# A change to a kernel

A Trainium2 kernel in Tile. Each change is traced through the code before it is run; then its result is given, and at the end why.

## The inputs

From the reference program:

~~~python
D_MODEL = 1024
BATCH = 1
SEQ = 1024
DEPTH = 1
CHUNK = 64
Q_BLOCK = 128
HEAD_DIM = 64
N_HEADS_SB = 8
N_HEADS_FOX = 8
D_SB = N_HEADS_SB * HEAD_DIM
D_FOX = N_HEADS_FOX * HEAD_DIM
N_BRANCH = 2
IN_SIZES = (D_SB, D_SB, D_SB, D_SB,
            D_FOX, D_FOX, D_FOX, D_FOX,
            N_HEADS_FOX,
            N_BRANCH * D_MODEL)
D_IN = sum(IN_SIZES)
EPS = 1e-6
NEG_BIG = -1e30
kernel_name = "hybrid_stickbreaking_fox_gated_block"
_drawn_inputs = setup_inputs
def setup_inputs(seed: int = 0) -> dict:
    key = jax.random.key(seed)
    ks = jax.random.split(key, 12)
    f32 = jnp.float32
    d = D_MODEL
    x = jax.random.normal(ks[0], (BATCH, SEQ, d), f32)
    c = jax.random.normal(ks[1], (BATCH, d), f32)
    w_ada = jax.random.normal(ks[2], (DEPTH, d, 3 * d), f32) * (0.5 * d ** -0.5)
    b_ada = 0.02 * jax.random.normal(ks[3], (DEPTH, 3 * d), f32)
    norm_g = 1.0 + 0.02 * jax.random.normal(ks[4], (DEPTH, d), f32)
    w_in = jax.random.normal(ks[5], (DEPTH, d, D_IN), f32) * d ** -0.5
    b_forget = jax.random.uniform(ks[6], (DEPTH, N_HEADS_FOX), f32, 1.0, 4.0)
    w_o_sb = jax.random.normal(ks[7], (DEPTH, D_SB, d), f32) * D_SB ** -0.5
    w_o_fox = jax.random.normal(ks[8], (DEPTH, D_FOX, d), f32) * D_FOX ** -0.5
    b_gate = 0.02 * jax.random.normal(ks[9], (DEPTH, N_BRANCH * d), f32)
    w_out = jax.random.normal(ks[10], (DEPTH, d, d), f32) * d ** -0.5
    final_g = 1.0 + 0.02 * jax.random.normal(ks[11], (d,), f32)
    return {"x": x, "c": c, "w_ada": w_ada, "b_ada": b_ada, "norm_g": norm_g,
            "w_in": w_in, "b_forget": b_forget, "w_o_sb": w_o_sb, "w_o_fox": w_o_fox,
            "b_gate": b_gate, "w_out": w_out, "final_g": final_g}
def setup_inputs(seed=0):
    import zlib
    import numpy as np
    out = dict(_drawn_inputs(seed))
    spreads = {}
    factors = {'b_ada': 3.693, 'norm_g': 6.929, 'b_gate': 8.0, 'final_g': 2.826}
    for name, (base, spread) in spreads.items():
        noise = np.random.default_rng([zlib.crc32(name.encode()), seed]).standard_normal(out[name].shape)
        drawn = base * np.exp(spread * noise) if base else spread * noise
        out[name] = __import__('jax').numpy.asarray(drawn.astype(out[name].dtype))
    for name, factor in factors.items():
        out[name] = (out[name] * factor).astype(out[name].dtype)
    return out
~~~

## The kernel

This version passes the check below.

~~~python
from contextlib import ExitStack
import concourse.bass as bass
import concourse.tile as tile
from concourse import mybir
from concourse.masks import make_identity
from concourse._compat import with_exitstack
F32 = mybir.dt.float32
F32R = mybir.dt.float32r
AF = mybir.ActivationFunctionType
ALU = mybir.AluOpType
PSUM = bass.MemoryType.PSUM
DRAM = bass.MemoryType.DRAM
P = 128
S = 1024
D = 1024
HD = 64
KB = D // P
TB = S // P
NEG_BIG = -1e30
EPS = 1e-6
QA, KA, VA, ZA, QB, KBCOL, VB, ZB = (512 * i for i in range(8))
FCOL = 4096
GCOL = 4104
@with_exitstack
def tile_hybrid_block(ctx, tc, x, c, w_ada, b_ada, norm_g, w_in, b_forget,
                      w_o_sb, w_o_fox, b_gate, w_out, final_g, out):
    nc = tc.nc
    x2 = x[0]
    out2 = out[0]
    wada = w_ada[0]
    win = w_in[0].rearrange("(kb p) n -> p kb n", p=P)
    wout = w_out[0]
    const = ctx.enter_context(tc.tile_pool(name="const", bufs=1))
    ps_z = ctx.enter_context(tc.tile_pool(name="ps_z", bufs=2, space=PSUM))
    ps_acc = ctx.enter_context(tc.tile_pool(name="ps_acc", bufs=2, space=PSUM))
    ps_tp = ctx.enter_context(tc.tile_pool(name="ps_tp", bufs=1, space=PSUM))
    ps_pv = ctx.enter_context(tc.tile_pool(name="ps_pv", bufs=1, space=PSUM))
    dram = ctx.enter_context(tc.tile_pool(name="dram", bufs=1, space=DRAM))
    zd = [dram.tile([P, S], F32, name=f"zd{i}") for i in range(8)]
    gd = [dram.tile([P, S], F32, name=f"gd{i}") for i in range(16)]
    yd = [dram.tile([P, S], F32, name=f"yd{i}") for i in range(8)]
    fd = dram.tile([8, S], F32, name="fd")
    gated = dram.tile([1, D], F32, name="gated")
    nc.scalar.preload_act_table_set("natural_log_exp_and_others")
    ident = const.tile([P, P], F32, name="ident")
    make_identity(nc, ident)
    ones = const.tile([P, 1], F32, name="ones")
    nc.vector.memset(ones, 1.0)
    rows = const.tile([56, P], F32, name="rows")
    nc.sync.dma_start(rows[0:8, :], c[0].rearrange("(j p) -> j p", p=P))
    nc.sync.dma_start(rows[8:24, :], b_ada[0, 0:2048].rearrange("(j p) -> j p", p=P))
    nc.sync.dma_start(rows[24:32, :], norm_g[0].rearrange("(j p) -> j p", p=P))
    nc.sync.dma_start(rows[32:48, :], b_gate[0].rearrange("(j p) -> j p", p=P))
    bfg = const.tile([8, 1], F32, name="bfg")
    nc.sync.dma_start(bfg, b_forget[0].rearrange("(h o) -> h o", o=1))
    cols = const.tile([P, 48], F32, name="cols")
    pt = ps_tp.tile([P, 512], F32, name="tp", tag="tp")
    nc.tensor.transpose(pt[:, :48], rows[:48, :], ident[:48, :48])
    nc.vector.tensor_copy(cols, pt[:, :48])
    cT = cols[:, 0:8]
    b_shift, b_scale = cols[:, 8:16], cols[:, 16:24]
    gT = cols[:, 24:32]
    bg = cols[:, 32:48]
    amul = const.tile([P, KB], F32, name="amul")
    ashf = const.tile([P, KB], F32, name="ashf")
    hpool = ctx.enter_context(tc.tile_pool(name="hpool", bufs=16))
    wpool = ctx.enter_context(tc.tile_pool(name="wpool", bufs=2))
    def h_tile(dt, name):
        return hpool.tile([P, S], dt, name=name, tag="h")
    hhi = [h_tile(F32R, "hhi") for k in range(KB)]
    hlo = [h_tile(F32R, "hlo") for k in range(KB)]
    def load_raw(src, shape, name="wraw"):
        raw = wpool.tile(shape, F32, name=name, tag="wraw", bufs=3)
        nc.sync.dma_start(raw, src)
        return raw
    def split(hi, lo, raw, pool=False):
        nc.scalar.copy(hi, raw)
        (nc.gpsimd if pool else nc.vector).tensor_sub(lo, raw, hi)
        return hi, lo
    def load_w(src, shape, pool=False):
        raw = load_raw(src, shape)
        whi = wpool.tile(shape, F32R, name="whi", tag="whi")
        wlo = wpool.tile(shape, F32R, name="wlo", tag="wlo")
        return split(whi, wlo, raw, pool)
    def wcol(col0):
        return win[:, :, col0:col0 + P]
    WSH = [P, KB, P]
    def mm3(ps, w, x, first, last):
        nc.tensor.matmul(ps, w[0], x[0], start=first, stop=False)
        nc.tensor.matmul(ps, w[0], x[1], start=False, stop=False)
        nc.tensor.matmul(ps, w[1], x[0], start=False, stop=last)
    def proj_mm(ps, w, hf, k, first, last):
        t = slice(hf * 512, hf * 512 + 512)
        mm3(ps, (w[0][:, k, :], w[1][:, k, :]), (hhi[k][:, t], hlo[k][:, t]), first, last)
    def newton_rsqrt(pool, r, a, n=1):
        u = pool.tile([P, n], F32, name="nwt", tag="nwt", bufs=2)
        nc.vector.tensor_mul(u, r, r)
        nc.vector.tensor_mul(u, u, a)
        nc.vector.tensor_scalar(u, u, -0.5, 1.5, ALU.mult, ALU.add)
        nc.vector.tensor_mul(r, r, u)
    with tc.tile_pool(name="start", bufs=1) as sp:
        xt = []
        for t in range(TB):
            xx = sp.tile([P, D], F32, name=f"x{t}")
            nc.sync.dma_start(xx, x2[t * P:(t + 1) * P, :])
            xt.append(xx)
        adas = {}
        def load_ada(k):
            ada = sp.tile([P, KB, 2, P], F32, name="ada", tag="ada", bufs=4)
            for j in range(2):
                nc.sync.dma_start(
                    ada[:, :, j, :],
                    wada[:, j * D + k * P: j * D + (k + 1) * P].rearrange("(q p) n -> p q n", p=P))
            adas[k] = ada
        raws = []
        for k, col in enumerate((QA, KA, VA)):
            raws.append(load_raw(wcol(col), WSH))
            load_ada(k)
        xnT = sp.tile([P, KB, S], F32, name="xnT")
        for t0, t1 in ((0, 3), (3, 6), (6, 8)):
            n = t1 - t0
            ssum = sp.tile([P, n], F32, name="ssum", tag="ssum", bufs=2)
            for t in range(t0, t1):
                sq = sp.tile([P, D], mybir.dt.bfloat16, name="sq")
                nc.scalar.activation(sq, xt[t], AF.Square, accum_out=ssum[:, t - t0:t - t0 + 1])
            inv = sp.tile([P, n], F32, name="inv", tag="inv", bufs=2)
            nc.vector.tensor_scalar(ssum, ssum, 1.0 / D, EPS, ALU.mult, ALU.add)
            nc.scalar.activation(inv, ssum, AF.Ln)
            nc.scalar.activation(inv, inv, AF.Exp, scale=-0.5)
            newton_rsqrt(sp, inv, ssum, n)
            for t in range(t0, t1):
                nc.vector.tensor_scalar(xt[t], xt[t], inv[:, t - t0:t - t0 + 1], None, ALU.mult)
                pt = ps_z.tile([P, S], F32, name="z", tag="z")
                for k in range(KB):
                    nc.tensor.transpose(pt[:, k * P:(k + 1) * P], xt[t][:, k * P:(k + 1) * P], ident)
                for b, copy in ((0, nc.vector.tensor_copy), (1, nc.scalar.copy)):
                    copy(xnT[:, 4 * b:4 * b + 4, t * P:(t + 1) * P],
                         pt[:, b * 512:(b + 1) * 512].rearrange("p (a b) -> p a b", a=4))
        first_w = []
        for i, raw in enumerate(raws):
            pool, nm = (wpool, ("whi", "wlo")) if i < 2 else (sp, ("vhi", "vlo"))
            first_w.append(split(pool.tile(WSH, F32R, name=nm[0]), pool.tile(WSH, F32R, name=nm[1]), raw, True))
        def modulate(k):
            if k not in adas:
                load_ada(k)
            ada = adas[k]
            am = sp.tile([P, 2, 2, P], F32, name="am", tag="am", bufs=2)
            for q in range(KB):
                o = am[:, q % 2]
                if q < 2:
                    nc.vector.tensor_scalar(o, ada[:, q], cT[:, q:q + 1], None, ALU.mult)
                else:
                    nc.vector.scalar_tensor_tensor(o, ada[:, q], cT[:, q:q + 1], o, ALU.mult, ALU.add)
            pm = ps_pv.tile([P, 512], F32, name="pv", tag="pv")
            for j in range(2):
                for i in range(2):
                    nc.tensor.matmul(pm[:, j:j + 1], am[:, i, j, :], ones, start=i == 0, stop=i == 1)
            nc.vector.tensor_add(ashf[:, k:k + 1], pm[:, 0:1], b_shift[:, k:k + 1])
            nc.vector.tensor_add(amul[:, k:k + 1], pm[:, 1:2], b_scale[:, k:k + 1])
            nc.vector.scalar_tensor_tensor(amul[:, k:k + 1], amul[:, k:k + 1], 1.0, gT[:, k:k + 1],
                                           ALU.add, ALU.mult)
            h32 = xnT[:, k, :]
            nc.scalar.activation(h32, h32, AF.Identity, bias=ashf[:, k:k + 1], scale=amul[:, k:k + 1])
            split(hhi[k], hlo[k], h32, pool=True)
        za = [ps_z.tile([P, S], F32, name="z", tag="z") for _ in range(2)]
        accs = [[z[:, 0:512], z[:, 512:1024]] for z in za]
        accs.append([ps_acc.tile([P, 512], F32, name="acc", tag="acc") for _ in range(2)])
        for k in range(2):
            modulate(k)
        for k in range(KB):
            if k + 2 < KB:
                modulate(k + 2)
            for w, a in zip(first_w, accs):
                for hf in range(2):
                    proj_mm(a[hf], w, hf, k, k == 0, k == KB - 1)
    class Filler:
        def __init__(self):
            self.units, self.debt = [], 0.0
        def add(self, units):
            self.units += units
        def run(self, steps):
            self.debt += steps
            while self.units and self.debt >= 0.5:
                if next(self.units[0], None) is None:
                    self.units.pop(0)
                else:
                    self.debt -= 1.0
            if not self.units:
                self.debt = 0.0
    filler = Filler()
    at = ctx.enter_context(tc.tile_pool(name="attn", bufs=1, reuse_waits="tile"))
    qs, ks, kx, vv, fb = {}, {}, {}, {}, {}
    def split_rows(dst, src, r, t, scale):
        own, oth = slice(r, r + HD), slice(HD - r, P - r)
        if scale == 1.0:
            nc.scalar.copy(dst[own, t], src[own, :])
            nc.vector.tensor_sub(dst[oth, t], src[own, :], dst[own, t])
        else:
            nc.scalar.activation(dst[own, t], src[own, :], AF.Copy, scale=scale)
            nc.vector.scalar_tensor_tensor(dst[oth, t], src[own, :], scale, dst[own, t],
                                           ALU.mult, ALU.subtract)
    def evac_q(p, hf, ps):
        t = slice(hf * 512, hf * 512 + 512)
        for j in range(2):
            if hf == 0:
                qs[p, j] = at.tile([P, S], F32R, name="qs", tag="qs", bufs=3)
            split_rows(qs[p, j], ps, j * HD, t, HD ** -0.5)
    def evac_k(p, hf, ps):
        t = slice(hf * 512, hf * 512 + 512)
        for j in range(2):
            if hf == 0:
                ks[p, j] = at.tile([P, S], F32R, name="ks", tag="ks", bufs=3)
                kx[p, j] = at.tile([P, S], F32R, name="kx", tag="kx", bufs=3)
            split_rows(ks[p, j], ps, j * HD, t, 1.0)
            nc.gpsimd.dma_start(kx[p, j][0:HD, t], ks[p, j][HD:P, t])
            nc.gpsimd.dma_start(kx[p, j][HD:P, t], ks[p, j][0:HD, t])
    def evac_v(p, hf, ps):
        if hf == 0:
            vv[p] = at.tile([P, TB, 2, P], F32R, name="vv", tag="vv", bufs=2)
        vt = at.tile([P, 512], F32, name="vt", tag="vt", bufs=1)
        nc.scalar.copy(vt, ps)
        pt = ps_tp.tile([P, 512], F32, name="tp", tag="tp")
        for j in range(4):
            nc.tensor.transpose(pt[:, j * P:(j + 1) * P], vt[:, j * P:(j + 1) * P], ident)
        src = pt.rearrange("p (a b d) -> p a b d", a=4, b=2)
        dst = vv[p][:, hf * 4:hf * 4 + 4]
        split(dst[:, :, :, 0:HD], dst[:, :, :, HD:P], src)
    stg = [None]
    def sigmoid(o, z):
        nc.scalar.activation(o, z, AF.Abs)
        nc.scalar.activation(o, o, AF.Exp, scale=-1.0)
        nc.scalar.activation(o, o, AF.Ln, bias=1.0)
        nc.vector.scalar_tensor_tensor(o, z, 0.0, o, ALU.min, ALU.subtract)
        nc.scalar.activation(o, o, AF.Exp)
    def evac_z(p, hf, ps):
        t = slice(hf * 512, hf * 512 + 512)
        if hf == 0:
            stg[0] = at.tile([P, S], F32, name="stg", tag="stg", bufs=1)
        o = stg[0][:, t]
        nc.vector.tensor_copy(o, ps)
        tmp = at.tile([P, 512], F32, name="sgt", tag="vt", bufs=1)
        sigmoid(tmp, o)
        nc.gpsimd.tensor_mul(o, o, tmp)
        if hf == 1:
            nc.sync.dma_start(zd[p], stg[0])
    def evac_g(j, hf, ps):
        t = slice(hf * 512, hf * 512 + 512)
        if hf == 0:
            stg[0] = at.tile([P, S], F32, name="stg", tag="stg", bufs=1)
        o = stg[0][:, t]
        if j < 8:
            tmp = at.tile([P, 512], F32, name="sgt", tag="vt", bufs=1)
            nc.vector.tensor_scalar(tmp, ps, bg[:, j:j + 1], None, ALU.add)
            sigmoid(o, tmp)
        else:
            nc.vector.tensor_scalar(o, ps, bg[:, j:j + 1], None, ALU.add)
        if hf == 1:
            nc.sync.dma_start(gd[j], stg[0])
    def acc_tile():
        return ps_acc.tile([P, 512], F32, name="acc", tag="acc")
    def proj(col0, evac, arg):
        box = []
        def unit(hf):
            if hf == 0:
                box.append(load_w(wcol(col0), WSH))
            ps = acc_tile()
            for k in range(KB):
                proj_mm(ps, box[0], hf, k, k == 0, k == KB - 1)
                yield 1
            evac(arg, hf, ps)
        return [unit(0), unit(1)]
    def qcol(p):
        return (QA if p < 4 else QB) + (p % 4) * P
    def proj_qk(p):
        return proj(qcol(p), evac_q, p) + proj(qcol(p) + 512, evac_k, p)
    def proj_v(p):
        return proj(qcol(p) + 1024, evac_v, p)
    def proj_z(p):
        return proj(qcol(p) + 1536, evac_z, p)
    def proj_g(j):
        return proj(GCOL + j * P, evac_g, j)
    def forget_gates():
        fraw = at.tile([P, KB, 8], F32, name="fraw")
        nc.sync.dma_start(fraw, win[:, :, FCOL:FCOL + 8])
        wf = at.tile([P, KB, 40], F32R, name="wf", tag="pw", bufs=6)
        nc.vector.memset(wf.bitcast(F32), 0.0)
        split(wf[:, :, 0:8], wf[:, :, 32:40], fraw)
        fl = at.tile([8, S], F32, name="fl", tag="fb", bufs=2)
        for hf in range(2):
            t = slice(hf * 512, hf * 512 + 512)
            ps = acc_tile()
            for k in range(KB):
                nc.tensor.matmul(ps[:40], wf[:, k, :], hhi[k][:, t], start=k == 0, stop=False)
                nc.tensor.matmul(ps[:40], wf[:, k, :], hlo[k][:, t], start=False, stop=k == KB - 1)
            f0 = at.tile([8, 512], F32, name="f0", tag="vt", bufs=1)
            nc.scalar.activation(f0, ps[32:40, :], AF.Identity, bias=bfg)
            nc.vector.tensor_add(fl[:, t], ps[0:8, :], f0)
        fa = at.tile([8, S], F32, name="fa", tag="fb", bufs=2)
        nc.scalar.activation(fa, fl, AF.Abs)
        nc.scalar.activation(fa, fa, AF.Exp, scale=-1.0)
        nc.scalar.activation(fa, fa, AF.Ln, bias=1.0)
        nc.vector.scalar_tensor_tensor(fa, fl, 0.0, fa, ALU.min, ALU.subtract)
        nc.vector.tensor_tensor_scan(fl, fa, fa, 0.0, ALU.add, ALU.bypass)
        nc.vector.tensor_scalar(fl, fl, -1.0, None, ALU.mult)
        nc.sync.dma_start(fd, fl)
    def residual_gate():
        acc = at.tile([P, D], F32, name="gacc", tag="fb", bufs=2)
        for k in range(KB):
            ar = load_raw(wada[k * P:(k + 1) * P, 2 * D:3 * D], [P, D])
            if k == 0:
                nc.vector.tensor_scalar(acc, ar, cT[:, 0:1], None, ALU.mult)
            else:
                nc.vector.scalar_tensor_tensor(acc, ar, cT[:, k:k + 1], acc, ALU.mult, ALU.add)
        row = at.tile([1, D], F32, name="grow", tag="fb", bufs=2)
        nc.sync.dma_start(row, b_ada[0:1, 2 * D:3 * D])
        for hf in range(2):
            t = slice(hf * 512, hf * 512 + 512)
            ps = acc_tile()
            nc.tensor.matmul(ps[:1], ones, acc[:, t], start=True, stop=True)
            nc.vector.tensor_add(row[:, t], ps[:1], row[:, t])
        nc.sync.dma_start(gated, row)
    def scores(p, j, i):
        n = (i + 1) * P
        nq = max(n, 256)
        z = ps_z.tile([P, S], F32, name="z", tag="z")
        nch = 1 if nq <= 512 else 2
        w = nq // nch
        tq = slice(i * P, (i + 1) * P)
        for ch in range(nch):
            s = slice(ch * w, ch * w + w)
            o = z[:, ch * 512:ch * 512 + w]
            nc.tensor.matmul(o, qs[p, j][:, tq], ks[p, j][:, s], start=True, stop=False)
            nc.tensor.matmul(o, qs[p, j][:, tq], kx[p, j][:, s], start=False, stop=True)
        if nch == 1:
            return z[:, :n], (lambda tl: tl[:, :n])
        return (z.rearrange("p (a b) -> p a b", a=2)[:, :, :w],
                lambda tl: tl[:, :n].rearrange("p (a b) -> p a b", a=2))
    def block_sb(p, j, i):
        n = (i + 1) * P
        dg = slice(i * P, n)
        z, v3 = scores(p, j, i)
        L = at.tile([P, S], F32, name="pw", tag="pw", bufs=6)
        nc.scalar.activation(v3(L), z, AF.Abs)
        nc.scalar.activation(L[:, :n], L[:, :n], AF.Exp, scale=-1.0)
        nc.scalar.activation(L[:, :n], L[:, :n], AF.Ln, bias=1.0)
        nc.vector.scalar_tensor_tensor(v3(L), z, 0.0, v3(L), ALU.max, ALU.add)
        nc.gpsimd.affine_select(L[:, dg], L[:, dg], [[-1, P]], ALU.is_gt, 0.0, base=0, channel_multiplier=1)
        nc.vector.tensor_tensor_scan(L[:, :n][:, ::-1],
                                     L[:, :n][:, ::-1], L[:, :n][:, ::-1], 0.0, ALU.add, ALU.bypass)
        nc.gpsimd.affine_select(L[:, dg], L[:, dg], [[-1, P]], ALU.is_gt, -NEG_BIG, base=0, channel_multiplier=1)
        nc.vector.tensor_tensor(v3(L), z, v3(L), ALU.subtract)
        nc.scalar.activation(L[:, :n], L[:, :n], AF.Exp)
        return L
    last_exp = [None]
    def block_fox(p, j, i):
        n = (i + 1) * P
        dg = slice(i * P, n)
        z, v3 = scores(p, j, i)
        F = fb[p, j]
        nc.gpsimd.affine_select(F[:, dg], F[:, dg], [[-1, P]], ALU.is_ge, NEG_BIG, base=0, channel_multiplier=1)
        L = at.tile([P, S], F32, name="pw", tag="pw", bufs=6)
        mx = at.tile([P, 1], F32, name="mx", tag="mx", bufs=4)
        nc.vector.tensor_tensor_reduce(v3(L), z, v3(F), 1.0, -3.0e38, ALU.add, ALU.max, mx)
        nc.vector.tensor_scalar(mx, mx, -1.0, None, ALU.mult)
        sm = at.tile([P, 1], F32, name="sm", tag="sm", bufs=4)
        last_exp[0] = nc.scalar.activation(L[:, :n], L[:, :n], AF.Exp, bias=mx, accum_out=sm)
        nc.vector.reciprocal(sm, sm)
        nc.vector.tensor_scalar(L[:, :n], L[:, :n], sm, None, ALU.mult)
        return L
    def pv(p, j, m, w0, w1, steps):
        rows_ = slice(j * HD, (j + 1) * HD)
        tcol = slice(m * 256, (m + 1) * 256)
        y2 = ps_pv.tile([P, 512], F32, name="pv", tag="pv")[:, :256]
        for g in range(m + 1):
            pt = ps_tp.tile([P, 512], F32, name="tp", tag="tp")
            hl = at.tile([P, 2, 512], F32R, name="pt", tag="pt", bufs=4)
            hi, lo = hl[:, 0, :], hl[:, 1, :]
            s0 = 2 * g * P
            if g < m:
                for b in range(2):
                    for a, w in enumerate((w0, w1)):
                        nc.tensor.transpose(pt[:, (2 * b + a) * P:(2 * b + a + 1) * P],
                                            w[:, s0 + b * P:s0 + (b + 1) * P], ident)
                live = slice(0, 512)
                off = (0, 256)
            else:
                nc.gpsimd.memset(hl[:, :, 0:P].bitcast(F32), 0.0)
                nc.tensor.transpose(pt[:, P:2 * P], w1[:, s0 + P:s0 + 2 * P], ident)
                nc.tensor.transpose(pt[:, 2 * P:3 * P], w0[:, s0:s0 + P], ident)
                nc.tensor.transpose(pt[:, 3 * P:4 * P], w1[:, s0:s0 + P], ident)
                live = slice(P, 512)
                off = (256, 0)
            split(hi[:, live], lo[:, live], pt[:, live])
            filler.run(steps)
            for b in range(2):
                v = vv[p][:, 2 * g + b, j, :]
                r = slice(off[b], off[b] + 256)
                nc.tensor.matmul(y2, v, hi[:, r], start=g == 0 and b == 0, stop=False)
                nc.tensor.matmul(y2, v, lo[:, r], start=False, stop=g == m and b == 1)
        tmp = at.tile([HD, 256], F32, name="y2t", tag="y2t", bufs=2)
        nc.scalar.copy(tmp, y2[HD:P, :])
        yt = at.tile([P, 256], F32, name="yT", tag="yT", bufs=2)[rows_, :]
        nc.vector.tensor_add(yt, y2[0:HD, :], tmp)
        if p < 7:
            nc.sync.dma_start(yd[p][rows_, tcol], yt)
        else:
            nc.vector.tensor_mul(yt, yt, zs7[0][rows_, tcol])
            split(yg[7][0][rows_, tcol], yg[7][1][rows_, tcol], yt)
    def attention(p, j, steps, between=None):
        block = block_sb if p < 4 else block_fox
        if p >= 4:
            h = (p - 4) * 2 + j
            fb[p, j] = at.tile([P, S], F32, name="fb", tag="fb", bufs=2)
            nc.sync.dma_start(fb[p, j], fd[h:h + 1, :].to_broadcast((P, S)))
        prev = None
        for m in range(3, -1, -1):
            w1 = block(p, j, 2 * m + 1)
            w0 = block(p, j, 2 * m)
            if prev is not None:
                pv(*prev, steps / 10.0)
            prev = (p, j, m, w0, w1)
            if m == 3:
                filler.run(steps / 10.0)
        pv(*prev, steps / 10.0)
    yg, zs7, mA, merged, g1 = {}, [None], [], [], {}
    def gate_branch(p, hi, lo):
        yr = load_raw(yd[p], [P, S])
        zr = load_raw(zd[p], [P, S])
        nc.vector.tensor_mul(yr, yr, zr)
        yg[p] = split(hi, lo, yr)
    def gate_a():
        for p in range(4):
            gate_branch(p, h_tile(F32R, "yah"), h_tile(F32R, "yal"))
        for n in range(8):
            g = h_tile(F32, "mA")
            nc.sync.dma_start(g, gd[n])
            mA.append(g)
    def gate_b4():
        zs7[0] = at.tile([P, S], F32, name="zs7", tag="qs", bufs=3)
        nc.sync.dma_start(zs7[0], zd[7])
        yg[7] = (at.tile([P, S], F32R, name="y7h", tag="ks", bufs=3),
                 at.tile([P, S], F32R, name="y7l", tag="kx", bufs=3))
        t = at.tile([P, 2, S], F32R, name="y4", tag="vv", bufs=2)
        gate_branch(4, t[:, 0, :], t[:, 1, :])
    def gate_b(p):
        gate_branch(p, at.tile([P, S], F32R, name="ybh", tag="ks", bufs=3),
                    at.tile([P, S], F32R, name="ybl", tag="kx", bufs=3))
    wo = [w_o_sb[0].rearrange("(kb p) n -> p kb n", p=P), w_o_fox[0].rearrange("(kb p) n -> p kb n", p=P)]
    def out_mm(ps, w, n, br, t):
        for k in range(4):
            y = yg[br * 4 + k]
            c0 = slice((n % 2) * P, (n % 2) * P + P)
            mm3(ps, (w[0][:, k, c0], w[1][:, k, c0]), (y[0][:, t], y[1][:, t]), k == 0, k == 3)
            yield 1
    def out_a():
        box = []
        def unit(n, hf):
            if hf == 0 and n % 2 == 0:
                box.append(load_w(wo[0][:, :, n * P:(n + 2) * P], [P, 4, 2 * P]))
            t = slice(hf * 512, hf * 512 + 512)
            ps = acc_tile()
            yield from out_mm(ps, box[-1], n, 0, t)
            nc.vector.tensor_mul(mA[n][:, t], ps, mA[n][:, t])
        return [unit(n, hf) for n in range(8) for hf in range(2)]
    MTAGS = [("pw", 6)] * 6 + [("pt", 4)] * 4 + [("qs", 3)] * 3 + [("fb", 2)] * 2 + [("stg", 1)]
    wsp = []
    def load_wout():
        k = len(wsp)
        raw = load_raw(wout[k * P:(k + 1) * P, :], [P, D])
        wsp.append(split(h_tile(F32R, "woh"), h_tile(F32R, "wol"), raw))
    def out_b():
        for n in range(8):
            if n % 2 == 0:
                w = load_w(wo[1][:, :, n * P:(n + 2) * P], [P, 4, 2 * P])
            g = load_raw(gd[8 + n], [P, S])
            with tc.issue_after(last_exp[0].ins):
                nc.scalar.activation(g, g, AF.Sigmoid)
            hl = []
            for i in range(2):
                tag, nb = MTAGS[2 * n + i]
                hl.append(at.tile([P, S], F32R, name="mrg", tag=tag, bufs=nb))
            ps = ps_z.tile([P, S], F32, name="z", tag="z")
            for hf in range(2):
                t = slice(hf * 512, hf * 512 + 512)
                for _ in out_mm(ps[:, t], w, n, 1, t):
                    pass
                nc.vector.tensor_mul(g[:, t], ps[:, t], g[:, t])
                nc.gpsimd.tensor_add(mA[n][:, t], mA[n][:, t], g[:, t])
                split(hl[0][:, t], hl[1][:, t], mA[n][:, t])
            merged.append(hl)
            for _ in range((1, 1, 1, 1, 1, 0, 1, 2)[n]):
                load_wout()
    for hf in range(2):
        evac_q(0, hf, accs[0][hf])
        evac_k(0, hf, accs[1][hf])
        evac_v(0, hf, accs[2][hf])
    zg = [u for p in range(4) for u in proj_z(p)]
    zg += [u for j in range(8, 16) for u in proj_g(j)]
    zg += [u for p in range(4, 8) for u in proj_z(p)]
    zg += [u for j in range(8) for u in proj_g(j)]
    share = [(4, 2), (3, 2), (2, 1), (2, 1), (2, 1), (2, 1), (1, 0)]
    assert sum(a + b for a, b in share) == 24
    def once(fn, *a):
        fn(*a)
        return
        yield
    for p in range(7):
        n0, n1 = share[p]
        filler.add(proj_v(p + 1) + zg[:2 * n0])
        if p == 2:
            filler.add([once(forget_gates)])
        if p == 3:
            filler.add([once(residual_gate)])
        attention(p, 0, 16 * (1 + n0))
        filler.run(1000)
        filler.add(proj_qk(p + 1) + zg[2 * n0:2 * (n0 + n1)])
        zg = zg[2 * (n0 + n1):]
        attention(p, 1, 16 * (2 + n1))
        filler.run(1000)
    gate_a()
    gate_b4()
    filler.add(out_a())
    attention(7, 0, 26)
    filler.add([once(gate_b, 5)])
    attention(7, 1, 26)
    gate_b(6)
    filler.run(1000)
    out_b()
    gf = at.tile([P, 2, D], F32, name="gf", tag="vv", bufs=2)
    gate, fg = gf[:, 0, :], gf[:, 1, :]
    nc.sync.dma_start(gate, gated.to_broadcast((P, D)))
    nc.sync.dma_start(fg, final_g.rearrange("(o n) -> o n", o=1).to_broadcast((P, D)))
    for t in range(TB):
        tt = slice(t * P, (t + 1) * P)
        xr = load_raw(x2[tt, :], [P, D])
        ps = ps_z.tile([P, D], F32, name="z", tag="z")
        for hf in range(2):
            n = slice(hf * 512, hf * 512 + 512)
            for k in range(KB):
                mm3(ps[:, n], (merged[k][0][:, tt], merged[k][1][:, tt]), (wsp[k][0][:, n], wsp[k][1][:, n]),
                    k == 0, k == KB - 1)
        r = wpool.tile([P, D], F32, name="r", tag="whi")
        nc.vector.tensor_mul(r, ps, gate)
        nc.vector.tensor_add(r, r, xr)
        ssum = at.tile([P, 1], F32, name="ssum", tag="mx", bufs=4)
        nc.scalar.activation(xr, r, AF.Square, accum_out=ssum)
        inv = at.tile([P, 1], F32, name="inv", tag="sm", bufs=4)
        nc.vector.tensor_scalar(ssum, ssum, 1.0 / D, EPS, ALU.mult, ALU.add)
        nc.scalar.activation(inv, ssum, AF.Sqrt)
        nc.vector.reciprocal(inv, inv)
        newton_rsqrt(at, inv, ssum)
        nc.vector.scalar_tensor_tensor(r, r, inv, fg, ALU.mult, ALU.mult)
        nc.sync.dma_start(out2[tt, :], r)
_INS = ['x', 'c', 'w_ada', 'b_ada', 'norm_g', 'w_in', 'b_forget', 'w_o_sb', 'w_o_fox', 'b_gate', 'w_out', 'final_g']
_OUTS = [((1, 1024, 1024), 'float32')]
def kernel(**inputs):
    import numpy as _np
    import concourse.bacc as _bacc
    import concourse.tile as _tile
    from concourse import mybir as _mybir
    from concourse.bass_utils import run_bass_kernel_spmd as _run
    nc = _bacc.Bacc("TRN2", target_bir_lowering=False, num_devices=1)
    arrays, args = {}, []
    for name in _INS:
        a = _np.ascontiguousarray(inputs[name])
        arrays[f"in_{name}_dram"] = a
        args.append(nc.dram_tensor(f"in_{name}_dram", a.shape, _mybir.dt.from_np(a.dtype), kind="ExternalInput").ap())
    for i, (shape, dtype) in enumerate(_OUTS):
        dt = _mybir.dt.from_np(_np.dtype(dtype))
        args.append(nc.dram_tensor(f"out_{i}_dram", shape, dt, kind="ExternalOutput").ap())
    with _tile.TileContext(nc) as tc:
        tile_hybrid_block(tc, *args)
    r = _run(nc, [arrays], core_ids=[0])
    got = tuple(r.results[0][f"out_{i}_dram"] for i in range(len(_OUTS)))
    return got[0]
~~~

## The check

Each version is built for the chip and then run in the instruction-level simulator with its race detector on. The run must end, and the outputs must be finite and agree with the reference within bounds. A version can fail by a data race, a semaphore race, a deadlock, NaN or inf, wrong values, a read of memory that it has not written, or a refusal by the build. The simulator fills memory that was never written with NaN and refuses most reads of bytes that still belong to an earlier tile. Tile gives a tile its slot at its first write; tiles of one tag take their slots in the order in which the code first writes them, while other ready work may be reordered; a deadlock over slots is found when the kernel is built.

## Change 1, to the kernel above

~~~diff
--- before.py
+++ after.py
@@ -36,7 +36,6 @@
     ps_tp = ctx.enter_context(tc.tile_pool(name="ps_tp", bufs=1, space=PSUM))
     ps_pv = ctx.enter_context(tc.tile_pool(name="ps_pv", bufs=1, space=PSUM))
     dram = ctx.enter_context(tc.tile_pool(name="dram", bufs=1, space=DRAM))
-    zd = [dram.tile([P, S], F32, name=f"zd{i}") for i in range(8)]
     gd = [dram.tile([P, S], F32, name=f"gd{i}") for i in range(16)]
     yd = [dram.tile([P, S], F32, name=f"yd{i}") for i in range(8)]
     fd = dram.tile([8, S], F32, name="fd")
@@ -173,20 +172,35 @@
             for w, a in zip(first_w, accs):
                 for hf in range(2):
                     proj_mm(a[hf], w, hf, k, k == 0, k == KB - 1)
+    class Unit:
+        def __init__(self, gen, load=None):
+            self.gen, self.load = gen, load
+        def preload(self):
+            if self.load is not None:
+                self.load()
+                self.load = None
     class Filler:
         def __init__(self):
-            self.units, self.debt = [], 0.0
-        def add(self, units):
-            self.units += units
+            self.units, self.debt, self.last = [], 0.0, None
         def run(self, steps):
             self.debt += steps
-            while self.units and self.debt >= 0.5:
-                if next(self.units[0], None) is None:
+            while self.units and self.debt >= 0.5 and self.last is not False:
+                u = self.units[0]
+                u.preload()
+                for v in self.units[1:3]:
+                    if v.load is not None:
+                        v.preload()
+                        break
+                if next(u.gen, None) is None:
                     self.units.pop(0)
+                    if u is self.last:
+                        self.last = False
                 else:
                     self.debt -= 1.0
-            if not self.units:
-                self.debt = 0.0
+        def finish(self, unit):
+            while unit in self.units:
+                self.run(1.0)
+            self.debt, self.last = 0.0, None
     filler = Filler()
     at = ctx.enter_context(tc.tile_pool(name="attn", bufs=1, reuse_waits="tile"))
     qs, ks, kx, vv, fb = {}, {}, {}, {}, {}
@@ -232,17 +246,16 @@
         nc.scalar.activation(o, o, AF.Ln, bias=1.0)
         nc.vector.scalar_tensor_tensor(o, z, 0.0, o, ALU.min, ALU.subtract)
         nc.scalar.activation(o, o, AF.Exp)
+    zs = {}
     def evac_z(p, hf, ps):
         t = slice(hf * 512, hf * 512 + 512)
         if hf == 0:
-            stg[0] = at.tile([P, S], F32, name="stg", tag="stg", bufs=1)
-        o = stg[0][:, t]
+            zs[p] = at.tile([P, S], F32, name="zs", tag="zs" if p < 7 else "stg", bufs=1)
+        o = zs[p][:, t]
         nc.vector.tensor_copy(o, ps)
         tmp = at.tile([P, 512], F32, name="sgt", tag="vt", bufs=1)
         sigmoid(tmp, o)
         nc.gpsimd.tensor_mul(o, o, tmp)
-        if hf == 1:
-            nc.sync.dma_start(zd[p], stg[0])
     def evac_g(j, hf, ps):
         t = slice(hf * 512, hf * 512 + 512)
         if hf == 0:
@@ -261,14 +274,12 @@
     def proj(col0, evac, arg):
         box = []
         def unit(hf):
-            if hf == 0:
-                box.append(load_w(wcol(col0), WSH))
             ps = acc_tile()
             for k in range(KB):
                 proj_mm(ps, box[0], hf, k, k == 0, k == KB - 1)
                 yield 1
             evac(arg, hf, ps)
-        return [unit(0), unit(1)]
+        return [Unit(unit(0), lambda: box.append(load_w(wcol(col0), WSH))), Unit(unit(1))]
     def qcol(p):
         return (QA if p < 4 else QB) + (p % 4) * P
     def proj_qk(p):
@@ -280,7 +291,7 @@
     def proj_g(j):
         return proj(GCOL + j * P, evac_g, j)
     def forget_gates():
-        fraw = at.tile([P, KB, 8], F32, name="fraw")
+        fraw = at.tile([P, KB, 8], F32, name="fraw", tag="y2t", bufs=2)
         nc.sync.dma_start(fraw, win[:, :, FCOL:FCOL + 8])
         wf = at.tile([P, KB, 40], F32R, name="wf", tag="pw", bufs=6)
         nc.vector.memset(wf.bitcast(F32), 0.0)
@@ -401,10 +412,10 @@
         nc.scalar.copy(tmp, y2[HD:P, :])
         yt = at.tile([P, 256], F32, name="yT", tag="yT", bufs=2)[rows_, :]
         nc.vector.tensor_add(yt, y2[0:HD, :], tmp)
+        nc.gpsimd.tensor_mul(yt, yt, zs[p][rows_, tcol])
         if p < 7:
             nc.sync.dma_start(yd[p][rows_, tcol], yt)
         else:
-            nc.vector.tensor_mul(yt, yt, zs7[0][rows_, tcol])
             split(yg[7][0][rows_, tcol], yg[7][1][rows_, tcol], yt)
     def attention(p, j, steps, between=None):
         block = block_sb if p < 4 else block_fox
@@ -422,12 +433,9 @@
             if m == 3:
                 filler.run(steps / 10.0)
         pv(*prev, steps / 10.0)
-    yg, zs7, mA, merged, g1 = {}, [None], [], [], {}
+    yg, mA, merged = {}, [], []
     def gate_branch(p, hi, lo):
-        yr = load_raw(yd[p], [P, S])
-        zr = load_raw(zd[p], [P, S])
-        nc.vector.tensor_mul(yr, yr, zr)
-        yg[p] = split(hi, lo, yr)
+        yg[p] = split(hi, lo, load_raw(yd[p], [P, S]), p % 2 == 1)
     def gate_a():
         for p in range(4):
             gate_branch(p, h_tile(F32R, "yah"), h_tile(F32R, "yal"))
@@ -436,8 +444,6 @@
             nc.sync.dma_start(g, gd[n])
             mA.append(g)
     def gate_b4():
-        zs7[0] = at.tile([P, S], F32, name="zs7", tag="qs", bufs=3)
-        nc.sync.dma_start(zs7[0], zd[7])
         yg[7] = (at.tile([P, S], F32R, name="y7h", tag="ks", bufs=3),
                  at.tile([P, S], F32R, name="y7l", tag="kx", bufs=3))
         t = at.tile([P, 2, S], F32R, name="y4", tag="vv", bufs=2)
@@ -452,26 +458,31 @@
             c0 = slice((n % 2) * P, (n % 2) * P + P)
             mm3(ps, (w[0][:, k, c0], w[1][:, k, c0]), (y[0][:, t], y[1][:, t]), k == 0, k == 3)
             yield 1
+    def wo_load(br, n):
+        return load_w(wo[br][:, :, n * P:(n + 2) * P], [P, 4, 2 * P])
     def out_a():
         box = []
         def unit(n, hf):
-            if hf == 0 and n % 2 == 0:
-                box.append(load_w(wo[0][:, :, n * P:(n + 2) * P], [P, 4, 2 * P]))
             t = slice(hf * 512, hf * 512 + 512)
             ps = acc_tile()
-            yield from out_mm(ps, box[-1], n, 0, t)
+            yield from out_mm(ps, box[n // 2], n, 0, t)
             nc.vector.tensor_mul(mA[n][:, t], ps, mA[n][:, t])
-        return [unit(n, hf) for n in range(8) for hf in range(2)]
+        def load(n):
+            return lambda: box.append(wo_load(0, n))
+        return [Unit(unit(n, hf), load(n) if hf == 0 and n % 2 == 0 else None) for n in range(8) for hf in range(2)]
     MTAGS = [("pw", 6)] * 6 + [("pt", 4)] * 4 + [("qs", 3)] * 3 + [("fb", 2)] * 2 + [("stg", 1)]
     wsp = []
     def load_wout():
         k = len(wsp)
         raw = load_raw(wout[k * P:(k + 1) * P, :], [P, D])
         wsp.append(split(h_tile(F32R, "woh"), h_tile(F32R, "wol"), raw))
+    wnext = [None]
     def out_b():
         for n in range(8):
             if n % 2 == 0:
-                w = load_w(wo[1][:, :, n * P:(n + 2) * P], [P, 4, 2 * P])
+                w = wnext[0]
+                if n < 6:
+                    wnext[0] = wo_load(1, n + 2)
             g = load_raw(gd[8 + n], [P, S])
             with tc.issue_after(last_exp[0].ins):
                 nc.scalar.activation(g, g, AF.Sigmoid)
@@ -494,36 +505,47 @@
         evac_q(0, hf, accs[0][hf])
         evac_k(0, hf, accs[1][hf])
         evac_v(0, hf, accs[2][hf])
-    zg = [u for p in range(4) for u in proj_z(p)]
-    zg += [u for j in range(8, 16) for u in proj_g(j)]
-    zg += [u for p in range(4, 8) for u in proj_z(p)]
-    zg += [u for j in range(8) for u in proj_g(j)]
-    share = [(4, 2), (3, 2), (2, 1), (2, 1), (2, 1), (2, 1), (1, 0)]
-    assert sum(a + b for a, b in share) == 24
     def once(fn, *a):
-        fn(*a)
-        return
-        yield
+        def gen():
+            fn(*a)
+            return
+            yield
+        return Unit(gen())
+    gs = [proj_g(j) for j in list(range(8, 16)) + list(range(8))]
+    shares = [(2, 1), (2, 1), (2, 1), (2, 1), (1, 1), (0, 1), (0, 1)]
+    plan = {}
     for p in range(7):
-        n0, n1 = share[p]
-        filler.add(proj_v(p + 1) + zg[:2 * n0])
+        n0, n1 = shares[p]
+        a = proj_z(p) + proj_v(p + 1)
+        b = proj_qk(p + 1)
+        for _ in range(n0):
+            a += gs.pop(0)
+        for _ in range(n1):
+            b += gs.pop(0)
         if p == 2:
-            filler.add([once(forget_gates)])
+            a.append(once(forget_gates))
         if p == 3:
-            filler.add([once(residual_gate)])
-        attention(p, 0, 16 * (1 + n0))
-        filler.run(1000)
-        filler.add(proj_qk(p + 1) + zg[2 * n0:2 * (n0 + n1)])
-        zg = zg[2 * (n0 + n1):]
-        attention(p, 1, 16 * (2 + n1))
-        filler.run(1000)
+            a.append(once(residual_gate))
+        if p == 6:
+            b += proj_z(7)
+        plan[p, 0], plan[p, 1] = a, b
+    assert not gs
+    tail_a = out_a()
+    for key in sorted(plan):
+        filler.units += plan[key]
+    for p in range(7):
+        for j in range(2):
+            filler.last = plan[p, j][-1]
+            attention(p, j, 8 * len(plan[p, j]))
+            filler.finish(plan[p, j][-1])
     gate_a()
     gate_b4()
-    filler.add(out_a())
+    filler.units += tail_a
     attention(7, 0, 26)
-    filler.add([once(gate_b, 5)])
+    filler.units.append(once(gate_b, 5))
     attention(7, 1, 26)
     gate_b(6)
+    wnext[0] = wo_load(1, 0)
     filler.run(1000)
     out_b()
     gf = at.tile([P, 2, D], F32, name="gf", tag="vv", bufs=2)
~~~

### Trace

1. The hunks in order.
- `zd` (8 DRAM tiles) goes.
- New `Unit`; `Filler` gains a look-ahead preload over `units[1:3]`, a stop marker `last`, and `finish`.
- `evac_z` writes `zs[p]`, tag `zs` (bufs=1, 4 KiB), or `stg` for p = 7; the store to `zd` goes.
- `proj` moves `load_w` (`wraw` 3, `whi` 2, `wlo` 2) into a Unit load.
- `fraw` takes tag `y2t`.
- `pv` multiplies `yt` by `zs[p]` on GpSimd for every p.
- `gate_branch` only splits `yd[p]`; `zs7` goes.
- `out_a` and `out_b` take weights through `wo_load`, `box[n // 2]` and `wnext`.
- The driver builds `plan[p, j]`, with `proj_z(p)` at the head of `plan[p, 0]` and `proj_z(7)` at the end of `plan[6, 1]`.

2. Space: one 4 KiB tag more. In bytes per partition: hpool 16 x 4096 = 65536. wpool 7 x 4096 = 28672. attn: qs, ks, kx 9 x 4096 = 36864; vv 16384; vt 2048; stg 4096; zs 4096; fb 8192; pw 24576; pt 16384; y2t 2048; yT 2048: together 116736. The small tags mx, sm, nwt, padded to 32 bytes, give 320. const: 512 + 32 + 512 + 32 + 192 + 32 + 32 = 1344. The sum is 212608 against about 212800, so about 200 bytes remain. `fraw` (256 bytes) fits in a 1024-byte `y2t` slot. `make_identity` may take something of its own, which the lines do not show; on the printed tiles it fits.

3. Operands of `nc.gpsimd.tensor_mul(yt, yt, zs[p][rows_, tcol])`: `yt` and `zs` are both SBUF, F32, on the same partitions (0:64 or 64:128), 256 columns. The Trainium skill's PSUM page bars GpSimd from PSUM only, and neither operand is there. The new DMA of `yt` reads after it, and Tile orders the pair.

4. Weight slots: does look-ahead take a slot that still has readers to come? With u = A0, A is loaded and `units[1:3]` = A1, B0 loads B: two slots. With u = A1, B0 is already loaded. With u = B0, C takes A's slot, and A1 has been popped. A `once` unit only shifts the window: at the last G unit, `units[1:3]` = once, Q0, so Q takes the slot of a finished predecessor. At most two live pairs exist, and `box` is filled before the matmuls that index it.

5. Tail: does `wnext[0] = wo_load(1, 0)`, traced before `filler.run(1000)`, displace an `out_a` weight? Each attention makes 1 + 4 + 3 + 2 + 1 = 11 runs of 2.6, so two give 57.2 steps. `out_a` has 16 units of 4 steps. About 57 steps end 14 units and enter n = 7, whose weights are `box[3]`, loaded for n = 6. The other slot held n = 4, which is finished, and no load remains. `wo_load(1, 0)` takes that slot. In `out_b`, n = 0 loads for 2 after the `out_a` units have ended, and n = 2 loads for 4 over the finished slot of 0.

6. Counts: the shares take 9 + 7 = 16 gates, so `assert not gs` holds. `sorted(plan)` gives (0,0), (0,1), (1,0) and so on. `finish` empties up to the last unit, then sets `debt` to 0.0 and `last` to None. Once the last unit is popped, `last` is False and nothing of the next plan starts early. So `plan[p, 0]` always begins with z unit 0 untouched and debt 0.

7. Who writes `zs[p]` before `pv` reads it? The first `pv` of `attention(p, 0)` has m = 3 and reads `tcol` = 768:1024, the half written by `evac_z(p, 1, ...)`. That call comes from the z unit 1 generator, on the ninth `next`, after eight yields. So the trace must pass 16 paid steps and then make one more `next`, which `run` allows only with `debt >= 0.5`. Runs before the read: one after the m = 3 blocks, then four in `pv` (g = 0..3), five in all, each of `8 * len(plan[p, 0]) / 10`.

8. First trip, p = 0: `plan[0, 0]` is z 2, v 2, two gates 4, so 8 units, steps 64, 6.4 per run, 32 before the read. More than 16.5, and both halves are written. p = 1 is alike; p = 2 and 3 have 9 units, 7.2 per run, 36. p = 4: z, v, one gate = 6 units, 4.8 per run, 24. These close. For j = 1, `finish` has already ended the z units.

9. p = 5: `shares[5]` is (0, 1), so `a` is z 2 + v 2 = 4 units, steps 32, 3.2 per run. Run by hand from debt 0:
- run 1: 3.2, three yields, 0.2 left;
- run 2: 3.4, three yields, 0.4 left (6 so far);
- run 3: 3.6, yields 7 and 8, then the free `next` does `evac_z(5, 0)` and pops, then two yields of unit 1, -0.4 left (10);
- run 4: 2.8, three yields, -0.2 left (13);
- run 5: 3.0, three yields, 0.0 left (16).
The loop stops, since 0.0 is below 0.5. Rounding of about 1e-15 does not reach 0.5. The eighth matmul group of unit 1 is traced, but its `evac_z(5, 1)` is not.

10. What follows in `pv(5, 0, 3)`: the last PV matmuls, `tmp`, `yt`, then the multiply that reads `zs[5][0:64, 768:1024]`. `zs[5]` exists, as `evac_z(5, 0)` created it and wrote columns 0:512, so Python raises no KeyError. Columns 512:1024 of this tile have no writer yet. The tag has bufs=1, so those bytes are those of `zs[4]`. `evac_z(5, 1)` is traced only at the next `filler.run`, inside `pv(5, 0, 2)`. Dependencies follow trace order, so Tile makes that write wait for the read, not the reverse.

11. p = 6 has shares (0, 1) as well and repeats the count. p = 7: `plan[6, 1]` ends with `proj_z(7)`, and `finish` drains it before `attention(7, 0)`. The `stg` slot is reused only by the last `MTAGS` entry, after both attentions, so this one is sound.

12. Weighing: weight slots, tail loads and operand legality close, and space fits with little to spare. The read at head pair 5 comes on every schedule, because it is fixed by the order of the trace. It takes the second half of a tile whose slot still holds the gate of p = 4 there. The simulator is expected to refuse that read before any wrong value can be compared.

Verdict before the run: it reads memory that it has not written, or goes out of bounds (chance of passing: 4 in 100).

### Result

The version read memory that it had not written, or went out of bounds.

~~~text
RuntimeError: Attempt to read data for sbuf tensor zs_6029 (id: 608) accessed memory that's potentially conflicting with
  - zs_5043 (line 253, id: 485)
~~~

## Trying a fix

Step 9 found this fault, and step 10 its consequence: `zs_6029` is likely `zs[5]`, read in columns that still belong to `zs_5043`, likely `zs[4]`. Step 11's p = 6 has the same slip. Both `plan[p, 0]` lists need enough work to trace `evac_z(p, 1)` before the first `pv`.

~~~diff
--- before.py
+++ after.py
@@ -513,5 +513,5 @@
         return Unit(gen())
     gs = [proj_g(j) for j in list(range(8, 16)) + list(range(8))]
-    shares = [(2, 1), (2, 1), (2, 1), (2, 1), (1, 1), (0, 1), (0, 1)]
+    shares = [(2, 1), (2, 1), (2, 1), (2, 1), (1, 1), (1, 0), (1, 0)]
     plan = {}
     for p in range(7):
~~~

Six units in `plan[5, 0]` and `plan[6, 0]` give 4.8 per run and 24 before the read, against 16.5 needed, as p = 4 already has. The gates still sum to 16 in the same order, and no tile is added. The second lists keep their `proj_qk` units, and `finish` drains them. The risk is a fault that this refusal hid in head pair 7 or the tail, where the slot order was only read, not run. Chance of passing: 84 in 100.

The patched version passed the check.

The pass confirms that six units in `plan[5, 0]` and `plan[6, 0]` suffice; no run tested either share alone, and the patched version was not run on a chip. It cures the fault: the write is traced first. "before the first `pv`" is wrong: `evac_z(p, 1)` comes in the fourth run, inside that `pv`, ahead of its multiply. One gate moves from each second list. Draining the second z unit before the multiply would not depend on `shares`.

## Why change 1 failed

That a tile must be written before it is read is the checker's rule; the missing order comes from the code, where dependencies follow trace order. Before the change, `evac_z` stored to `zd`, and the multiplies by it came after the z units were drained. A chip (not run) would be harmed too: the multiply would take the gate of the previous head pair, and the later write is ordered behind it.

The trace in hindsight. The forecast was right. Step 9 decided it, and steps 7 and 10 supplied the missing writer and the one-slot tag. The space total of step 2 recounts to 212608 bytes, and its doubt about `make_identity` is settled, since the build produced a program. Step 3 calls the DMA of `yt` new, but the store to `yd` is unchanged; the new line is the multiply before it. Step 6 says that nothing of the next plan starts early. That holds for its generators, but while the last units of a plan run, the look-ahead over `units[1:3]` already loads the next unit's weights, which does not change the count of step 9. The second occurrence, p = 6 in step 11, has the same 3.2 per run; the patched version covers it by the same change in `shares`. The message does not name the head pair, so p = 5 rests on the count.

To carry over. When a value that was stored for a late read is instead consumed inside a loop paced by a step budget, count for the smallest plan whether the generator gets past its last yield, to the call that writes, before the first read is traced.
